# A change to a kernel

A Trainium2 kernel in raw Bass. Each change is traced through the code before it is run; then its result is given, and at the end why.

## The inputs

From the reference program:

~~~python
D_MODEL = 1024
BATCH = 1
SEQ = 256
DEPTH = 1
RNN_WIDTH = 1024
RNN_BLOCKS = 16
RNN_BLOCK_DIM = RNN_WIDTH // RNN_BLOCKS
CONV_WIDTH = 4
LRU_C = 8.0
N_HEADS = 8
HEAD_DIM = 128
ATTN_WIDTH = N_HEADS * HEAD_DIM
ROPE_DIM = HEAD_DIM // 4
ROPE_THETA = 500000.0
MOBA_BLOCK = 256
MOBA_TOPK = 3
Q_CHUNK = 256
N_EXPERTS = 32
TOP_K = 4
D_EXPERT = 1024
SWIGLU_LIMIT = 7.0
SWIGLU_ALPHA = 1.702
EXPERT_ROWS = 256
EPS = 1e-6
NEG = -1e30
kernel_name = 'hybrid_rglru_moba_moe'
_drawn_inputs = setup_inputs
def setup_inputs(seed: int = 0) -> dict:
    key = jax.random.key(seed)
    ks = jax.random.split(key, 21)
    f32 = jnp.float32
    def nrm(k, shape, scale):
        return jax.random.normal(k, shape, f32) * scale
    in_cols = 2 * RNN_WIDTH + 3 * ATTN_WIDTH + 2 * D_MODEL
    u = jax.random.uniform(ks[9], (DEPTH, RNN_WIDTH), f32, minval=0.9, maxval=0.999)
    s_lam = u ** (1.0 / LRU_C)
    return {
        'x': nrm(ks[0], (BATCH, SEQ, D_MODEL), 1.0),
        'norm_mix_g': 1.0 + nrm(ks[1], (DEPTH, D_MODEL), 0.02),
        'w_in': nrm(ks[2], (DEPTH, D_MODEL, in_cols), D_MODEL ** -0.5),
        'conv_w': nrm(ks[3], (DEPTH, CONV_WIDTH, RNN_WIDTH), CONV_WIDTH ** -0.5),
        'conv_b': nrm(ks[4], (DEPTH, RNN_WIDTH), 0.01),
        'lru_wx': nrm(ks[5], (DEPTH, RNN_BLOCKS, RNN_BLOCK_DIM, RNN_BLOCK_DIM), RNN_BLOCK_DIM ** -0.5),
        'lru_bx': nrm(ks[6], (DEPTH, RNN_WIDTH), 0.01),
        'lru_wa': nrm(ks[7], (DEPTH, RNN_BLOCKS, RNN_BLOCK_DIM, RNN_BLOCK_DIM), RNN_BLOCK_DIM ** -0.5),
        'lru_ba': nrm(ks[8], (DEPTH, RNN_WIDTH), 0.01),
        'lru_a_param': jnp.log(s_lam) - jnp.log1p(-s_lam),
        'w_proj_rnn': nrm(ks[10], (DEPTH, RNN_WIDTH, D_MODEL), RNN_WIDTH ** -0.5),
        'w_proj_attn': nrm(ks[11], (DEPTH, ATTN_WIDTH, D_MODEL), ATTN_WIDTH ** -0.5),
        'w_out': nrm(ks[12], (DEPTH, D_MODEL, D_MODEL), D_MODEL ** -0.5),
        'norm_ffn_g': 1.0 + nrm(ks[13], (DEPTH, D_MODEL), 0.02),
        'router_w': nrm(ks[14], (DEPTH, D_MODEL, N_EXPERTS), D_MODEL ** -0.5),
        'router_b': nrm(ks[15], (DEPTH, N_EXPERTS), 0.01),
        'expert_w_gu': nrm(ks[16], (DEPTH, N_EXPERTS, D_MODEL, 2 * D_EXPERT), D_MODEL ** -0.5),
        'expert_b_gu': nrm(ks[17], (DEPTH, N_EXPERTS, 2 * D_EXPERT), 0.01),
        'expert_w_down': nrm(ks[18], (DEPTH, N_EXPERTS, D_EXPERT, D_MODEL), D_EXPERT ** -0.5),
        'expert_b_down': nrm(ks[19], (DEPTH, N_EXPERTS, D_MODEL), 0.01),
        'norm_final_g': 1.0 + nrm(ks[20], (D_MODEL,), 0.02),
    }
def setup_inputs(seed=0):
    import zlib
    import numpy as np
    out = dict(_drawn_inputs(seed))
    spreads = {}
    factors = {'lru_bx': 21.683,
     'lru_ba': 34.255,
     'expert_b_gu': 8.0,
     'expert_b_down': 8.0,
     'norm_final_g': 8.727,
     'router_b': 2.706}
    for name, (base, spread) in spreads.items():
        noise = np.random.default_rng([zlib.crc32(name.encode()), seed]).standard_normal(out[name].shape)
        drawn = base * np.exp(spread * noise) if base else spread * noise
        out[name] = __import__('jax').numpy.asarray(drawn.astype(out[name].dtype))
    for name, factor in factors.items():
        out[name] = (out[name] * factor).astype(out[name].dtype)
    return out
~~~

## The kernel

This version passes the check below. Parts that the changes do not touch are left out, as marked.

~~~python
from contextlib import ExitStack
import numpy as np
import concourse.bass as bass
from concourse import mybir
D = 1024
T = 256
P = 128
KT = D // P
TT = T // P
H = 8
N_E = 32
TOP_K = 4
SLOTS = 64
PASSES = T // SLOTS
PER_PASS = N_E + 1
HALF = D // 2
EPS = 1e-6
NEG = -1e30
ROPE = 32
LRU_C = 8.0
WARM = 36
LIMIT = 7.0
ALPHA = 1.702
# ... lines 24 to 30 stand in the diff
GU_RUN = 2
DN_RUN = 4
def program(nc, x, vecs, rope, w_in, lru_wx, lru_wa, w_proj_rnn, w_proj_attn, w_out,
            router_w, router_b, w_gu, b_gu, w_down, b_down, norm_final_g, out):
    f32, f32r, bf16, i32 = mybir.dt.float32, mybir.dt.float32r, mybir.dt.bfloat16, mybir.dt.int32
    ALU, ACT, AX = mybir.AluOpType, mybir.ActivationFunctionType, mybir.AxisListType
# ... lines 37 to 39 left out
    with ctx:
        def sb(name, shape, dt=f32):
            return ctx.enter_context(nc.sbuf_tensor(name, shape, dt))
        def sem(name):
            return ctx.enter_context(nc.semaphore(name))
# ... lines 45 to 47 left out
        def at(name, kb, shape, dt=f32):
            return nc.alloc_sbuf_tensor_at(name, shape, dt, offset=slab0 + int(kb * KB))
# ... lines 50 to 67 left out
        b96 = at("b96", 176, [96, 2 * D])
        rot = [at("rot_q", 144, [ROPE, H, T]), at("rot_k", 152, [ROPE, H, T])]
        mix_hi, mix_lo = at("mix_hi", 168, [P, KT, T], f32r), at("mix_lo", 176, [P, KT, T], f32r)
        x1T, hn = at("x1T", 184, [P, KT, T]), at("hn", 168, [P, TT, D])
# ... lines 72 to 75 left out
        x_sb = at("x_sb", 160, [P, TT, D])
        gu = [[at(f"gu{par}_{m}", 96 * par + 16 * m, [P, GU_RUN, 2 * D]) for m in range(4)] for par in range(2)]
        dn = [at(f"dn{h}", 64 + 16 * h, [P, DN_RUN, D]) for h in range(2)]
        gfin = at("gfin", 160, [P, D])
        actT = at("actT", 164, [P, 4, P])
        y_sb = at("y_sb", 166, [P, 512])
        g1, l1, act_s = (at(n, 168 + 2 * i, [P, 512]) for i, n in enumerate(("g1", "l1", "act_s")))
        wT = [at(f"wT{i}", 174 + i, [P, T]) for i in range(2)]
        xg = at("xg", 176, [P, 512])
# ... lines 85 to 92 stand in the diff
        sel0 = at("sel0", 203.25, [P, TT, SLOTS])
        lg, rep = at("lg", 181, [P, TT, 36]), at("rep", 181.5, [P, TT, 36])
        mask, ex = at("mask", 182, [P, TT, N_E]), at("ex", 182.25, [P, TT, N_E])
# ... lines 96 to 102 stand in the diff
        rbb = sb("rbb", [P, N_E])
        ident = sb("ident", [P, P])
        tri = sb("tri", [P, P], bf16)
        ones = sb("ones", [P, P], bf16)
        iota = sb("iota", [P, SLOTS])
        ident3 = sb("ident3", [96, N_E + 1], bf16)
# ... lines 109 to 111 left out
        ss3, rstd3 = stat[:, 8:10], stat[:, 10:12]
# ... lines 113 to 121 left out
        cnt_i = sb("cnt_i", [1, 1], i32)
        ps = ctx.enter_context(nc.psum_tensor("ps", [P, 8, 512], f32))
        hn_rows = hn[:, :, :].rearrange("q t (k p) -> q t k p", k=KT)
        x_rows = x_sb[:, :, :].rearrange("q t (p k) -> q t k p", k=KT)
        def by_rows(t):
            return t.rearrange("q (j p) -> q j p", j=DN_RUN)
        def by_columns(t):
            return t.rearrange("q (p j) -> q j p", j=DN_RUN)
        x_landed = [sem(f"x_landed{t}") for t in range(TT)]
        gathered_half, xg_half = sem("gathered_half"), sem("xg_half")
        first_landed, spare_ready = sem("first_landed"), sem("spare_ready")
        w_landed = [sem(f"w_landed{i}") for i in range(LAND)]
        hi_ready, lo_ready, filled, evicted = sem("hi_ready"), sem("lo_ready"), sem("filled"), sem("evicted")
        gu_landed = [[sem(f"gu_landed{p}_{m}") for m in range(4)] for p in range(2)]
        dn_landed = [sem(f"dn_landed{h}") for h in range(2)]
        (vec_landed, rope_landed, wx_landed, wa_landed, b96_landed, rw_landed, rbb_landed,
         bdn_landed, gfin_landed, out_landed) = (sem(n + "_landed") for n in (
# ... lines 139 to 145 stand in the diff
        xT_hi = sem("xT_hi")
        absap_ready, expap_ready, cc_ready = sem("absap_ready"), sem("expap_ready"), sem("cc_ready")
        xc_ready, rope_done = sem("xc_ready"), sem("rope_done")
        gates_filled, gates_read, tanh_done, a_ready = (sem(n) for n in (
            "gates_filled", "gates_read", "tanh_done", "a_ready"))
        zsig_ready, sxc_ready, a2_ready, m2_ready, mult_ready, gelu_ready, hg_ready, hghi_ready, hglo_ready = (
            sem(n) for n in ("zsig_ready", "sxc_ready", "a2_ready", "m2_ready", "mult_ready", "gelu_ready",
                             "hg_ready", "hghi_ready", "hglo_ready"))
        s_filled, negmax_ready, p_exp, p_ready = (sem(n) for n in (
            "s_filled", "negmax_ready", "p_exp", "p_ready"))
        pT_filled, pT_ready, o_filled, ohi_ready, o_ready = (sem(n) for n in (
            "pT_filled", "pT_ready", "o_filled", "ohi_ready", "o_ready"))
        mixr_done, mixsum_ready, mixhi_ready, mix_ready = (sem(n) for n in (
            "mixr_done", "mixsum_ready", "mixhi_ready", "mix_ready"))
        x1_ready, ss2_ready, var2_ready, sd2_ready, rstd2_ready, hn_ready = (sem(n) for n in (
            "x1_ready", "ss2_ready", "var2_ready", "sd2_ready", "rstd2_ready", "hn_ready"))
        x1T_filled, x1T_ready, x1T_last, rw_scaled, sel0_ready = (sem(n) for n in (
            "x1T_filled", "x1T_ready", "x1T_last", "rw_scaled", "sel0_ready"))
        part0_ready, rest_ready, part1_ready, parts_ready = (sem(n) for n in (
            "part0_ready", "rest_ready", "part1_ready", "parts_ready"))
        lg_filled, negm_ready, ex_ready, mask_ready, pos_filled, pos_ready = (sem(n) for n in (
            "lg_filled", "negm_ready", "ex_ready", "mask_ready", "pos_filled", "pos_ready"))
        gates_ready, count_ready, gT_filled, gT_ready, y_opened = (sem(n) for n in (
            "gates_ready", "count_ready", "gT_filled", "gT_ready", "y_opened"))
        sel_ready, gathered, xg_ready = sem("sel_ready"), sem("gathered"), sem("xg_ready")
        gu_used, dn_used, gu_read = sem("gu_used"), sem("dn_used"), sem("gu_read")
# ... lines 172 to 184 stand in the diff
        block = ctx.enter_context(nc.Block())
        @block.sync
        def _(sp):
            for t in range(TT):
                sp.dma_start(x_sb[:, t, :], x[0, t * P:(t + 1) * P, :]).then_inc(x_landed[t], 16)
            sp.dma_start(vec[:, :, :], vecs.rearrange("p (n k) -> p n k", n=N_VEC)).then_inc(vec_landed, 16)
            blocks = [w_in[0, :, c:c + 512] for c in range(0, 7 * D, 512)]
            for w in (w_proj_rnn, w_proj_attn, w_out):
                blocks += [w[0, :, 0:512], w[0, :, 512:1024]]
            def load_gu(row, par, wait, ms=range(4)):
                src = w_gu_rows[ds(row, D), :].rearrange("(p k) n -> p k n", p=P)
                for m in ms:
                    wait(m)
                    sp.dma_start(gu[par][m][:, :, :], src[:, GU_RUN * m:GU_RUN * m + GU_RUN, :]).then_inc(
                        gu_landed[par][m], 16)
            def load_dn(row, wait, hs=range(2)):
                for h in hs:
                    wait(h)
                    src = w_dn_rows[ds(row + h * HALF, HALF), :].rearrange("(p j) n -> p j n", p=P)
                    sp.dma_start(dn[h][:, :, :], src).then_inc(dn_landed[h], 16)
            for u, src in enumerate(blocks):
                if u >= LAND:
                    sp.wait_ge(lo_ready, PIECES * (u - LAND + 1))
                src = src.rearrange("(k p) n -> p k n", p=P)
                if u == 0:
                    sp.dma_start(land[0][:, :, 0:256], src[:, :, 0:256]).then_inc(first_landed, 16)
                    sp.dma_start(land[0][:, :, 256:512], src[:, :, 256:512]).then_inc(w_landed[0], 16)
                else:
                    sp.dma_start(land[u % LAND][:, :, :], src).then_inc(w_landed[u % LAND], 16)
                if u == 1:
# ... lines 215 to 217 left out
                    for w, bd, landed in ((lru_wx, wx_bd, wx_landed), (lru_wa, wa_bd, wa_landed)):
                        for odd in range(2):
                            src = w[0].rearrange("(j o) i k -> o i j k", o=2)[odd]
                            sp.dma_start(bd[64 * odd:64 * odd + 64, :, 64 * odd:64 * odd + 64], src).then_inc(
# ... lines 222 to 225 left out
                    sp.dma_start(rbb[:, :], router_b[0:1, :].to_broadcast([P, N_E])).then_inc(rbb_landed, 16)
                for i, (z, after) in enumerate(((z_q, 7), (z_k, 9))):
                    if u == after:
                        sp.wait_ge(evicted, 4 + (12, 16)[i])
                        for half in range(2):
                            sp.dma_start(rot[i][16 * half:16 * half + 16, :, :],
                                         z[16 * (1 - half):16 * (1 - half) + 16, :, :]).then_inc(rot_landed[i], 16)
                if u == 17:
                    sp.wait_ge(filled, 29)
                    for q in range(4):
                        sp.dma_start(bdn4[32 * q:32 * q + 32, :], b_down[0, :, (q % 2) * HALF:(q % 2 + 1) * HALF]
                                     ).then_inc(bdn_landed, 16)
                if u == 13:
                    load_dn(0, lambda h: sp.wait_ge(hg_ready, 1), [1])
                if u == 15:
                    load_gu(D, 1, lambda m: sp.wait_ge(s_filled, H), [0])
                if u == 16:
                    load_gu(D, 1, lambda m: sp.wait_ge(filled, 28), [1])
            load_dn(0, lambda h: sp.wait_ge(filled, 36), [0])
            load_gu(D, 1, lambda m: sp.wait_ge(filled, 36), [2])
# ... lines 246 to 272 stand in the diff
            def link(ins):
                steps[0] += 1
                ins.then_inc(pool_step, 1)
                pool.wait_ge(pool_step, steps[0])
            link(pool.memset(ident[:, :], 0.0))
            pool.affine_select(out=ident[:, :], in_=ident[:, :], compare_op=ALU.not_equal, fill=1.0, base=0,
# ... lines 279 to 284 left out
            link(pool.memset(ones[:, :], 1.0))
            pool.affine_select(out=tri[:, :], in_=ones[:, :], compare_op=ALU.is_ge, fill=0.0, base=-1,
                               pattern=[[1, P]], channel_multiplier=-1).then_inc(consts_ready, 1)
            with pool.Fori(0, N_BLK // LAND, 1) as it:
                for q in range(PIECES * LAND):
# ... lines 290 to 296 stand in the diff
            for third in range(3):
                ins = pool.affine_select(out=ident3[:, :], in_=ident3[:, :], compare_op=ALU.not_equal, fill=1.0,
                                         base=-32 * third, pattern=[[-1, N_E + 1]], channel_multiplier=1)
                if third < 2:
                    link(ins)
            ins.then_inc(iota_ready, 1)
            pool.wait_ge(y_opened, 1)
            pool.wait_ge(hn_ready, TT)
            pool.dma_start(gfin[:, :], norm_final_g.rearrange("(o n) -> o n", o=1).to_broadcast([P, D])).then_inc(
                gfin_landed, 16)
        @block.tensor
        def _(pe):
            mm = nc.tensor.matmul
            def keep_clock(bank, n):
                for _ in range(n):
                    mm(ps[:, bank, :], ones[:, :], ones[:, :].unsqueeze(1).to_broadcast([P, 4, P]),
# ... lines 313 to 316 left out
            for t in range(TT):
                pe.wait_ge(xs_ready, t + 1)
                for k in range(KT):
                    last = nc.tensor.transpose(ps[:, 4 + k // 2, (k % 2) * T + t * P:(k % 2) * T + (t + 1) * P],
                                               xs[:, t, k * P:(k + 1) * P], ident[:, :])
                    if t == TT - 1 and k % 2 == 1:
                        last.then_inc(xT_filled, 1)
            def transposed(h, bank, src_hi, src_lo, base=0, first=False):
                for c in range(2):
                    b = (2 * h + c) % PIECES
                    to = ps[:, bank, c * T:(c + 1) * T]
# ... lines 328 to 334 left out
                    for k in range(KT):
                        last = mm(to, w_lo[:, b, k, :], src_hi[:, k, :], start=False, stop=k == KT - 1)
                last.then_inc(filled, 1)
            def natural(h, bank, src_hi, src_lo, mixing=False):
                b = (2 * h) % PIECES
                for t in range(TT):
                    to = ps[:, bank, t * T:(t + 1) * T].rearrange("p (c n) -> p c n", c=2)
# ... lines 342 to 352 left out
                    for k in range(early):
                        last = mm(to, src_hi[:, k, rows], w_lo[:, b:b + 2, k, :], start=False, stop=k == KT - 1)
# ... lines 355 to 388 left out
            def transpose_p(i):
# ... lines 390 to 392 left out
                for c in range(3):
                    last = nc.tensor.transpose(ps[:, 6, c * P:(c + 1) * P], s_sb[i % 2][:, c * P:(c + 1) * P],
                                               ident[:, :])
                last.then_inc(pT_filled, 1)
            def times_v(i):
# ... lines 398 to 406 left out
                mm(o[:, P:T], v1, pT[i % 2][:, T:384], start=False, stop=True).then_inc(o_filled, 1)
# ... lines 408 to 431 left out
            def transpose_x1(n):
                pe.wait_ge(x1_ready, n + 1)
                for c in range(2):
                    for t in range(TT):
                        last = nc.tensor.transpose(ps[:, 4 + n, c * T + t * P:c * T + (t + 1) * P],
                                                   x_sb[:, t, (2 * n + c) * P:(2 * n + c + 1) * P], ident[:, :])
                last.then_inc(x1T_filled, 1)
            def logits(n):
# ... lines 440 to 443 left out
                for t in range(TT):
                    for k in (2 * n, 2 * n + 1):
                        last = mm(ps[:, 4 + t, 0:N_E], x1T[:, k, t * P:(t + 1) * P], rw[:, k, :],
                                  start=n == 0 and k == 0, stop=n == 3 and k == KT - 1)
                if n == 3:
                    last.then_inc(lg_filled, 1)
# ... lines 450 to 458 left out
            logits(1)
            logits(2)
            def open_y(t):
                for h in range(2):
                    last = mm(ps[:, 2 * t + h, :], ident[:, :], x_sb[:, t, h * HALF:(h + 1) * HALF],
# ... lines 464 to 470 stand in the diff
            mm(ps[:, 7, N_E:2 * N_E], ones[:, :], maskb[:, 0, :], start=True, stop=False)
            mm(ps[:, 7, N_E:2 * N_E], tri[:, :], maskb[:, 1, :], start=False, stop=True)
            mm(ps[:, 7, 64:96], ones[:, :], maskb[:, 0, :], start=True, stop=False)
            mm(ps[:, 7, 64:96], ones[:, :], maskb[:, 1, :], start=False, stop=True).then_inc(pos_filled, 1)
            keep_clock(3, 3)
            def gather(buf):
                for k in range(KT):
                    for n, (t, q) in enumerate((t, q) for t in range(TT) for q in range(3)):
                        last = mm(ps[:, 6, k * SLOTS:(k + 1) * SLOTS], part[q][:, t, k * P:(k + 1) * P],
                                  sel[buf][:, t, :], start=n == 0, stop=n == 3 * TT - 1)
                last.then_inc(gathered, 1)
            pe.wait_ge(sel0_ready, 1)
            pe.wait_ge(hn_ready, TT)
            for half in range(2):
                if half == 1:
                    pe.wait_ge(count_ready, 1)
                for j in range(4):
                    k = 4 * half + j
                    for t in range(TT):
                        last = mm(ps[:, 6 + half, j * SLOTS:(j + 1) * SLOTS], hn[:, t, k * P:(k + 1) * P],
                                  sel0[:, t, :], start=t == 0, stop=t == TT - 1)
                last.then_inc((gathered_half, gathered)[half], 1)
            pe.wait_ge(bias_ready, 2)
            def add_b_down():
                pe.wait_ge(gates_ready, 1)
                for t in range(TT):
                    last = nc.tensor.transpose(ps[:, 7, t * P:(t + 1) * P], gates4[:, t], ident[:, :])
                last.then_inc(gT_filled, 1)
                pe.wait_ge(gT_ready, 1)
                pe.wait_ge(bdn_landed, 64)
# ... lines 501 to 511 stand in the diff
                    pe.wait_ge(xg_ready, X + (par + 1))
                pe.wait_ge(gu_read, E + (par + 1))
                for c in range(2):
                    for h in range(2):
                        mm(ps[64 * h:64 * h + 64, 4 + c, :], bsel[par][:, :],
                           bias3[:, c * D + h * HALF:c * D + (h + 1) * HALF], start=True, stop=False)
                for m in range(4):
                    pe.wait_ge(gu_landed[par][m], 8 * E + 16)
                    if first and m == 2:
                        pe.wait_ge(xg_ready, 1)
                    for r in range(GU_RUN):
                        k = GU_RUN * m + r
                        for c in range(2):
                            for h in range(2):
                                last = mm(ps[64 * h:64 * h + 64, 4 + c, :], xg[:, k * SLOTS:(k + 1) * SLOTS],
# ... lines 527 to 537 stand in the diff
                gather(1 - par)
                pe.wait_ge(wT_ready, E + (par + 1))
                if meanwhile:
                    meanwhile()
                elif at_once:
# ... lines 543 to 552 stand in the diff
                    combine(1 - par, 1)
                pe.wait_ge(actT_ready, E + (par + 1))
# ... lines 555 to 590 stand in the diff
            act.wait_ge(spare_ready, 1)
            A(spare, spare, ACT.Sqrt)
            for t in range(TT):
                act.wait_ge(x_landed[t], 16)
                A(xc[:, 4 * t:4 * t + 4, :], x_sb[:, t, :].rearrange("p (c t) -> p c t", c=4), ACT.Square,
                  accum_out=ss[:, t:t + 1]).then_inc(ss_ready, 1)
                act.wait_ge(var_ready, t + 1)
                A(rstd[:, t:t + 1], rstd[:, t:t + 1], ACT.Sqrt).then_inc(sd_ready, 1)
            def split_hi(q):
# ... lines 600 to 606 left out
                A(w_hi[:, q % PIECES], land[u % LAND][:, :, (q % PIECES) * P:(q % PIECES + 1) * P],
                  ACT.Copy).then_inc(hi_ready, 1)
            v_quarter = v_sb[:, :, :].rearrange("p t (c n) -> p c t n", c=4)
            def evict(h):
                act.wait_ge(filled, h + 1)
                bank = ps[:, h % 4, :].rearrange("p (c t) -> p c t", c=2)
                if 16 <= h < 20:
                    to = v_quarter[:, h - 16]
                else:
                    z = (z_x, z_gate, z_q, z_k, None, z_gr, z_ga)[h // 4]
                    to = z[:, 2 * (h % 4):2 * (h % 4) + 2, :]
                A(to, bank, ACT.Copy).then_inc(evicted, 1)
# ... lines 619 to 628 left out
            for k in range(KT):
                if k % 2 == 0:
                    act.wait_ge(xT_filled, k // 2 + 1)
                A(x_hi[:, k, :], ps[:, 4 + k // 2, (k % 2) * T:(k % 2 + 1) * T], ACT.Copy,
                  scale=vec[:, V_GMIX, k:k + 1]).then_inc(xT_hi, 1)
# ... lines 634 to 636 left out
            A(spu, spu, ACT.Exp, scale=-1.0).then_inc(expap_ready, 1)
# ... lines 638 to 643 left out
            for j in range(KT):
                act.wait_ge(gates_filled, j + 1)
                A(sx[:, j, :], ps[:, 4 + j % 4, 0:T], ACT.Sigmoid, bias=vec[:, V_BX, j:j + 1])
                A(sa[:, j, :], ps[:, 4 + j % 4, T:2 * T], ACT.Sigmoid, bias=vec[:, V_BA, j:j + 1]).then_inc(
# ... lines 648 to 686 left out
            def keep_o(i):
                act.wait_ge(o_filled, i + 1)
                A(o_hi[:, i, :], ps[:, 7, 0:T], ACT.Copy).then_inc(ohi_ready, 1)
# ... lines 690 to 698 left out
            A(z_gr[:, :, :], z_gr[:, :, :], ACT.Sigmoid).then_inc(zsig_ready, 1)
            turn(28)
            keep_o(H - 1)
            A(z_ga[:, :, :], z_ga[:, :, :], ACT.Sigmoid).then_inc(zsig_ready, 1)
            for h in range(29, 38):
                if h != 35:
                    turn(h)
                if h >= 32 and h < 36:
                    j = h - 32
                    act.wait_ge(mixsum_ready, j + 1)
                    A(mix_hi[:, 2 * j:2 * j + 2, :], z_ga[:, 2 * j:2 * j + 2, :], ACT.Copy).then_inc(mixhi_ready, 1)
# ... lines 710 to 712 left out
            for n in range(4):
# ... lines 714 to 717 left out
                if n < 3:
                    act.wait_ge(x1T_filled, n + 1)
                    act.wait_ge(lo_ready, 4 * N_BLK)
                    A(x1T[:, 2 * n:2 * n + 2, :], ps[:, 4 + n, :].rearrange("p (c t) -> p c t", c=2),
                      ACT.Copy).then_inc(x1T_ready, 1)
            act.wait_ge(var2_ready, 1)
            A(rstd2, rstd2, ACT.Sqrt).then_inc(sd2_ready, 1)
            act.wait_ge(rstd2_ready, 1)
            A(hn_rows[:, 1], x_rows[:, 1], ACT.Copy, scale=rstd2[:, 1:2]).then_inc(hn_ready, 1)
            act.wait_ge(negm_ready, 1)
            for t in range(TT):
                A(ex[:, t, :], lg[:, t, 0:N_E], ACT.Exp, bias=negm[:, t:t + 1]).then_inc(ex_ready, 1)
            act.wait_ge(hn_ready, TT)
            for t in range(TT):
                A(part[0][:, t, :], hn[:, t, :], ACT.Copy).then_inc(part0_ready, 1)
            for t in range(TT):
                act.wait_ge(rest_ready, t + 1)
                A(part[1][:, t, :], hn[:, t, :], ACT.Copy).then_inc(part1_ready, 1)
            A(spare, spare, ACT.Sigmoid)
            def expert(E, par, meanwhile=None):
                act.wait_ge(wT_filled, E + (par + 1))
                A(wT[par][:, :], ps[:, 7, 0:T], ACT.Copy).then_inc(wT_ready, 1)
                act.wait_ge(glu_ready, E + (par + 1))
                A(act_s[:, :], g1[:, :], ACT.Sigmoid, scale=ALPHA).then_inc(sig_ready, 1)
                if meanwhile:
                    meanwhile()
                act.wait_ge(dn_used, 2 * E + 2 * (par + 1))
                A(y_sb[:, :], ps[:, 6, :], ACT.Copy).then_inc(y_ready, 1)
            def keep_gates():
                act.wait_ge(gT_filled, 1)
# ... lines 748 to 768 stand in the diff
            steps = [0]
            def link(ins):
                steps[0] += 1
                ins.then_inc(dve_step, 1)
                dve.wait_ge(dve_step, steps[0])
            def rsqrt_mean(total, r, t, summed, var):
                dve.wait_ge(summed, t + 1)
                V.tensor_scalar(r[:, t:t + 1], total[:, t:t + 1], 1.0 / D, EPS, ALU.mult, ALU.add).then_inc(var, 1)
            def reciprocal_of(r, t, sd):
                dve.wait_ge(sd, t + 1)
                link(V.reciprocal(r[:, t:t + 1], r[:, t:t + 1]))
            V.memset(spare, 1.0).then_inc(spare_ready, 1)
            for t in range(TT):
                rsqrt_mean(ss, rstd, t, ss_ready, var_ready)
                reciprocal_of(rstd, t, sd_ready)
# ... lines 784 to 895 left out
            def bank(b):
# ... lines 897 to 944 left out
            V.tensor_scalar(maskb[:, :, :], rep[:, :, 0:N_E], HIGH, None, ALU.is_equal).then_inc(mask_ready, 1)
            link(V.tensor_scalar(mask[:, :, :], rep[:, :, 0:N_E], HIGH, None, ALU.is_equal))
            dve.wait_ge(pos_filled, 1)
            V.scalar_tensor_tensor(out=pos[:, :, 0:N_E], in0=ps[:, 7, 0:2 * N_E].rearrange("p (t e) -> p t e", t=TT),
                                   scalar=1.0, in1=mask[:, :, :], op0=ALU.add, op1=ALU.mult).then_inc(pos_ready, 1)
            dve.wait_ge(pos_ready, 1)
            dve.wait_ge(iota_ready, 1)
# ... lines 952 to 955 left out
            V.tensor_copy(cnt_i[:, :], cmax).then_inc(count_ready, 1)
# ... lines 957 to 967 left out
            def weigh(buf, e):
# ... lines 969 to 972 left out
                ins.then_inc(sel_ready, 1)
            def build(e, buf):
                V.tensor_copy(bsel[buf][:, :], ident3[:, ds(e, 1)].to_broadcast([96, SLOTS]))
                for t in range(TT):
                    V.tensor_scalar(sel[buf][:, t, :], iota[:, :], pos[:, t, ds(e, 1)], None, ALU.is_equal)
                weigh(buf, e)
            V.memset(stat[:, 30:31], 0.0).then_inc(gu_read, 1)
            def take_tokens():
                V.tensor_tensor(xg[:, :].rearrange("p (k s) -> p k s", k=KT),
                                ps[:, 6, :].rearrange("p (k s) -> p k s", k=KT),
                                vec[:, V_GROW, :].unsqueeze(2).to_broadcast([P, KT, SLOTS]), ALU.mult).then_inc(
                    xg_ready, 1)
            for half in range(2):
                dve.wait_ge((gathered_half, gathered)[half], 1)
                V.tensor_tensor(xg[:, half * 256:(half + 1) * 256].rearrange("p (k s) -> p k s", k=4),
                                ps[:, 6 + half, 0:256].rearrange("p (k s) -> p k s", k=4),
                                vec[:, V_GROW, 4 * half:4 * half + 4].unsqueeze(2).to_broadcast([P, 4, SLOTS]),
                                ALU.mult).then_inc((xg_half, xg_ready)[half], 1)
                if half == 0:
                    dve.wait_ge(gates_ready, 1)
                    weigh(0, 0)
            for t in range(TT):
                dve.wait_ge(part0_ready, t + 1)
                V.tensor_tensor(hn[:, t, :], hn[:, t, :], part[0][:, t, :], ALU.subtract).then_inc(rest_ready, 1)
            for t in range(TT):
# ... lines 998 to 1005 stand in the diff
                dve.wait_ge(gu_read, E + (par + 2))
                V.scalar_tensor_tensor(out=l1[:, :], in0=l1[:, :], scalar=1.0, in1=g1[:, :], op0=ALU.add, op1=ALU.mult).then_inc(
                    t_ready, 1)
# ... lines 1009 to 1039 stand in the diff
    a = {k: np.ascontiguousarray(v) for k, v in inputs.items()}
    rows = [a["norm_mix_g"][0], *a["conv_w"][0], a["conv_b"][0], a["lru_bx"][0], a["lru_ba"][0], a["lru_a_param"][0],
            a["norm_ffn_g"][0], a["norm_ffn_g"][0].reshape(P, KT).T.reshape(D)]
    vecs = np.ascontiguousarray(np.stack(rows).reshape(N_VEC, KT, P).transpose(2, 0, 1).reshape(P, N_VEC * KT))
    half = ROPE // 2
    inv = (500000.0 ** (-np.arange(half, dtype=np.float32) * np.float32(2.0 / ROPE))).astype(np.float32)
# ... lines 1046 to 1063 left out
~~~

## The check

Each version is built for the chip and then run in the instruction-level simulator with its race detector on. The run must end, and the outputs must be finite and agree with the reference within bounds. A version can fail by a data race, a semaphore race, a deadlock, NaN or inf, wrong values, a read of memory that it has not written, or a refusal by the build. The simulator fills memory that was never written with NaN and refuses most reads of bytes that still belong to an earlier tile.

## Change 1, to the kernel above

~~~diff
--- before.py
+++ after.py
@@ -24,7 +24,6 @@
 CONV = 4
 LAND = 2
 N_BLK = 20
-TURN = 8
 PIECES = 4
 LOW, HIGH = -3.0e38, 3.0e38
 V_GMIX, V_CONVW, V_CONVB, V_BX, V_BA, V_AP, V_GFFN, V_GROW, N_VEC = 0, 1, 5, 6, 7, 8, 9, 10, 11
@@ -85,8 +84,9 @@
         sel_g = [at(f"sel_g{i}", 178 + i, [P, TT, P]) for i in range(2)]
         sel = [at(f"sel{i}", 180 + i / 4, [P, TT, SLOTS], bf16) for i in range(2)]
         bsel = [at(f"bsel{i}", 180.5 + i / 8, [96, SLOTS], bf16) for i in range(2)]
-        fin = at("fin", 168, [P, TT, D])
-        squares = at("squares", 176, [P, TT, D])
+        actT_last, y_last = at("actT_last", 176, [P, 4, P]), at("y_last", 170, [P, 512])
+        squares = at("squares", 184, [P, TT, D], bf16)
+        fin = at("fin", 188, [P, TT, D])
         part = [at(f"part{i}", 184 + 4 * i, [P, TT, D], bf16) for i in range(3)]
         bias3 = at("bias3", 196, [96, 2 * D], bf16)
         bdn4, gT4 = at("bdn4", 200, [P, HALF]), at("gT4", 202, [P, T])
@@ -96,7 +96,6 @@
         m8, v8 = at("m8", 182.5, [P, TT, 8]), at("v8", 182.5625, [P, TT, 8])
         maskb = at("maskb", 182.625, [P, TT, N_E], bf16)
         gates4 = at("gates4", 182.75, [P, TT, 4, N_E])
-        zrow = at("zrow", 203, [1, P], bf16)
         gates, pos = sb("gates", [P, TT, N_E + 1]), sb("pos", [P, TT, N_E + 1])
         vec = sb("vec", [P, N_VEC, KT])
         rw = sb("rw", [P, KT, N_E])
@@ -139,7 +138,7 @@
              "vec", "rope", "wx", "wa", "b96", "rw", "rbb", "bdn", "gfin", "out"))
         rot_landed = [sem("rotq_landed"), sem("rotk_landed")]
         consts_ready, bd_zeroed, pool_step = sem("consts_ready"), sem("bd_zeroed"), sem("pool_step")
-        iota_ready, zrow_ready = sem("iota_ready"), sem("zrow_ready")
+        iota_ready = sem("iota_ready")
         bias_ready, dve_step = sem("bias_ready"), sem("dve_step")
         ss_ready, var_ready, sd_ready, xs_ready = (sem(n) for n in ("ss_ready", "var_ready", "sd_ready", "xs_ready"))
         xT_filled, xT_ready = sem("xT_filled"), sem("xT_ready")
@@ -172,13 +171,16 @@
         wT_filled, wT_ready, glu_ready, sig_ready, t_ready, act_ready = (sem(n) for n in (
             "wT_filled", "wT_ready", "glu_ready", "sig_ready", "t_ready", "act_ready"))
         actT_filled, actT_ready, y_ready = sem("actT_filled"), sem("actT_ready"), sem("y_ready")
+        dn_early, y_right, added = sem("dn_early"), sem("y_right"), sem("added")
+        rstd3_ready, fin_left, scaled3 = sem("rstd3_ready"), sem("fin_left"), sem("scaled3")
         moe_done, ss3_ready, var3_ready, sd3_ready, fin_ready = (sem(n) for n in (
             "moe_done", "ss3_ready", "var3_ready", "sd3_ready", "fin_ready"))
         w_gu_rows = w_gu.rearrange("l e k n -> (l e k) n")
         w_dn_rows = w_down.rearrange("l e k n -> (l e k) n")
-        def overflow_passes(eng, body):
+        def most_rows(eng):
             eng.wait_ge(count_ready, 1)
-            most = eng.value_load(cnt_i[0:1, 0:1], min_val=0, max_val=T)
+            return eng.value_load(cnt_i[0:1, 0:1], min_val=0, max_val=T)
+        def overflow_passes(eng, most, body):
             with eng.If(most > SLOTS):
                 with eng.Fori(1, PASSES, 1) as p:
                     body(p)
@@ -246,27 +248,30 @@
             load_gu(D, 1, lambda m: sp.wait_ge(mix_ready, 4), [3])
             load_gu(0, 0, lambda m: sp.wait_ge(lo_ready, 76 + 4 * m), [0, 1])
             load_gu(0, 0, lambda m: sp.wait_ge(filled, 40), [2, 3])
-            def load_pair(E, row):
-                load_gu(row, 0, lambda m: sp.wait_ge(gu_used, 4 * E + (m + 1 - 8)))
-                load_dn(row, lambda h: sp.wait_ge(dn_used, 2 * E + (h + 1 - 2)))
-                load_gu(row + D, 1, lambda m: sp.wait_ge(gu_used, 4 * E + (m + 1 - 4)))
-                load_dn(row + D, lambda h: sp.wait_ge(dn_used, 2 * E + (h + 1)))
-            with sp.Fori(1, TURN, 1) as i:
+            with sp.Fori(1, N_E // 2, 1) as i:
                 load_gu(i * (2 * D), 0, lambda m: sp.wait_ge(gu_used, 4 * (2 * i) + (m + 1 - 8)))
                 load_dn(i * (2 * D) - D, lambda h: sp.wait_ge(dn_used, 4 * i + (h + 1 - 4)))
                 load_gu(i * (2 * D) + D, 1, lambda m: sp.wait_ge(gu_used, 4 * (2 * i) + (m + 1 - 4)))
                 load_dn(i * (2 * D), lambda h: sp.wait_ge(dn_used, 4 * i + (h + 1 - 2)))
-            load_dn((2 * TURN - 1) * D, lambda h: sp.wait_ge(dn_used, 4 * TURN + (h + 1 - 4)))
-            with sp.Fori(TURN, N_E // 2, 1) as i:
-                load_pair(2 * i, i * (2 * D))
+            most = most_rows(sp)
+            load_dn((N_E - 1) * D, lambda h: sp.wait_ge(dn_used, 2 * (N_E - 1) - 1), [0])
+            sp.wait_ge(dn_used, 2 * (N_E - 1))
+            src = w_dn_rows[(N_E - 1) * D + HALF:N_E * D, :].rearrange("(p j) n -> p j n", p=P)
+            sp.dma_start(dn[1][:, 0:2, :], src[:, 0:2, :]).then_inc(dn_early, 16)
+            sp.dma_start(dn[1][:, 2:4, :], src[:, 2:4, :]).then_inc(dn_landed[1], 16)
             def again(p):
                 with sp.Fori(0, N_E // 2, 1) as i:
-                    load_pair(p * N_E + 2 * i, i * (2 * D))
-            overflow_passes(sp, again)
-            for t in range(TT):
-                sp.wait_ge(fin_ready, t + 1)
-                sp.dma_start(out[0, t * P:(t + 1) * P, :], fin[:, t, :]).then_inc(out_landed, 16)
-            sp.wait_ge(out_landed, 16 * TT)
+                    E, row = p * N_E + 2 * i, i * (2 * D)
+                    load_gu(row, 0, lambda m: sp.wait_ge(gu_used, 4 * E + (m + 1 - 8)))
+                    load_dn(row, lambda h: sp.wait_ge(dn_used, 2 * E + (h + 1 - 2)))
+                    load_gu(row + D, 1, lambda m: sp.wait_ge(gu_used, 4 * E + (m + 1 - 4)))
+                    load_dn(row + D, lambda h: sp.wait_ge(dn_used, 2 * E + (h + 1)))
+            overflow_passes(sp, most, again)
+            sp.wait_ge(fin_ready, 1)
+            sp.dma_start(out[0, 0:P, :], fin[:, 0, :]).then_inc(out_landed, 16)
+            sp.wait_ge(fin_ready, 2)
+            sp.dma_start(out[0, P:2 * P, HALF:D], fin[:, 1, HALF:D]).then_inc(out_landed, 16)
+            sp.wait_ge(out_landed, 16 * 3)
         @block.gpsimd
         def _(pool):
             steps = [0]
@@ -290,7 +295,6 @@
                     pool.wait_ge(hi_ready, PIECES * LAND * it + (q + 1))
                     pool.tensor_tensor(w_lo[:, q % PIECES], land[q // PIECES][:, :, (q % PIECES) * P:(q % PIECES + 1) * P],
                                        w_hi[:, q % PIECES].bitcast(f32), ALU.subtract).then_inc(lo_ready, 1)
-            pool.memset(zrow[:, :], 0.0).then_inc(zrow_ready, 1)
             link(pool.iota(iota[:, :], pattern=[[1, SLOTS]], base=1, channel_multiplier=0,
                            allow_small_or_imprecise_dtypes=True))
             link(pool.memset(ident3[:, :], 0.0))
@@ -464,7 +468,6 @@
                               start=True, stop=False)
                 last.then_inc(y_opened, 1)
             logits(3)
-            pe.wait_ge(zrow_ready, 1)
             keep_clock(3, 5)
             pe.wait_ge(mask_ready, 1)
             mm(ps[:, 7, 0:N_E], tri[:, :], maskb[:, 0, :], start=True, stop=True)
@@ -501,11 +504,12 @@
                 for q in range(4):
                     t, rows = q // 2, slice(32 * q, 32 * q + 32)
                     mm(ps[:, q, :], gT4[rows, t * P:(t + 1) * P], bdn4[rows, :], start=False, stop=False)
-            def combine(par, t):
+            def combine(par, t, y=y_sb, stop=False):
                 for h in range(2):
-                    mm(ps[:, 2 * t + h, :], wT[par][64 * h:64 * h + 64, t * P:(t + 1) * P],
-                       y_sb[64 * h:64 * h + 64, :], start=False, stop=False)
-            def expert(E, X, par, meanwhile=None, first=False, at_once=False):
+                    last = mm(ps[:, 2 * t + h, :], wT[par][64 * h:64 * h + 64, t * P:(t + 1) * P],
+                              y[64 * h:64 * h + 64, :], start=False, stop=stop)
+                return last
+            def up(E, X, par, first=False):
                 if first:
                     pe.wait_ge(xg_half, 1)
                 else:
@@ -527,11 +531,27 @@
                                           gu[par][m][:, r, c * D + h * HALF:c * D + (h + 1) * HALF],
                                           start=False, stop=k == KT - 1)
                     last.then_inc(gu_used, 1)
+            def turn_weights(X, par):
                 pe.wait_ge(parts_ready, TT)
                 pe.wait_ge(sel_ready, X + (par + 1))
                 for t in range(TT):
                     last = nc.tensor.transpose(ps[:, 7, t * P:(t + 1) * P], sel_g[par][:, t, :], ident[:, :])
                 last.then_inc(wT_filled, 1)
+            def turn_act(E, par):
+                pe.wait_ge(act_ready, E + (par + 1))
+                for j in range(4):
+                    last = nc.tensor.transpose(ps[:, 7, j * P:(j + 1) * P], act_s[:, j * P:(j + 1) * P], ident[:, :])
+                last.then_inc(actT_filled, 1)
+            def down(half, bank=6, src=actT, js=range(DN_RUN)):
+                for j in js:
+                    for h in range(2):
+                        last = mm(ps[64 * h:64 * h + 64, bank, :], src[:, j, half * SLOTS:(half + 1) * SLOTS],
+                                  dn[half][:, j, h * HALF:(h + 1) * HALF],
+                                  start=half == 0 and j == 0, stop=half == 1 and j == DN_RUN - 1)
+                return last
+            def expert(E, X, par, meanwhile=None, first=False, at_once=False):
+                up(E, X, par, first)
+                turn_weights(X, par)
                 pe.wait_ge(sel_ready, X + (par + 2))
                 if not first:
                     pe.wait_ge(y_ready, E + par)
@@ -543,10 +563,7 @@
                     keep_clock(7, 5)
                 if not (first or at_once):
                     combine(1 - par, 0)
-                pe.wait_ge(act_ready, E + (par + 1))
-                for j in range(4):
-                    last = nc.tensor.transpose(ps[:, 7, j * P:(j + 1) * P], act_s[:, j * P:(j + 1) * P], ident[:, :])
-                last.then_inc(actT_filled, 1)
+                turn_act(E, par)
                 if first or at_once:
                     keep_clock(4, 3)
                 else:
@@ -555,36 +572,59 @@
                 pe.wait_ge(xg_ready, X + (par + 2))
                 for half in range(2):
                     pe.wait_ge(dn_landed[half], 16 * E + 16 * (par + 1))
-                    for j in range(DN_RUN):
-                        for h in range(2):
-                            last = mm(ps[64 * h:64 * h + 64, 6, :], actT[:, j, half * SLOTS:(half + 1) * SLOTS],
-                                      dn[half][:, j, h * HALF:(h + 1) * HALF],
-                                      start=half == 0 and j == 0, stop=half == 1 and j == DN_RUN - 1)
-                    last.then_inc(dn_used, 1)
+                    down(half).then_inc(dn_used, 1)
                 if at_once:
                     pe.wait_ge(y_ready, E + (par + 1))
-                    combine(par, 0)
-                    combine(par, 1)
+                    combine(par, 0, stop=True)
+                    combine(par, 1, stop=True).then_inc(added, 1)
+            def last_two():
+                E = N_E - 2
+                up(E, E, 0)
+                turn_weights(E, 0)
+                pe.wait_ge(sel_ready, E + 2)
+                pe.wait_ge(y_ready, E)
+                gather(1)
+                combine(1, 0)
+                turn_act(E, 0)
+                combine(1, 1)
+                up(E, E, 1)
+                pe.wait_ge(actT_ready, E + 1)
+                turn_weights(E, 1)
+                pe.wait_ge(dn_landed[0], 16 * (E + 1))
+                down(0).then_inc(dn_used, 1)
+                pe.wait_ge(wT_ready, E + 2)
+                turn_act(E, 1)
+                pe.wait_ge(dn_landed[1], 16 * (E + 1))
+                down(1).then_inc(dn_used, 1)
+                pe.wait_ge(y_ready, E + 1)
+                combine(0, 0)
+                pe.wait_ge(actT_ready, E + 2)
+                pe.wait_ge(gu_read, E + 3)
+                pe.wait_ge(dn_landed[0], 16 * (E + 2))
+                down(0, 4, actT_last).then_inc(dn_used, 1)
+                pe.wait_ge(dn_early, 16)
+                down(1, 4, actT_last, range(0, 2))
+                pe.wait_ge(dn_landed[1], 16 * (E + 2))
+                down(1, 4, actT_last, range(2, 4)).then_inc(dn_used, 1)
+                combine(0, 1)
+                pe.wait_ge(y_ready, E + 2)
+                pe.wait_ge(y_right, 1)
+                for t in range(TT):
+                    combine(1, t, y_last, stop=True).then_inc(moe_done, 1)
             expert(0, 0, 0, lambda: (open_y(0), open_y(1)), first=True)
             expert(0, 0, 1, add_b_down)
-            with pe.Fori(1, N_E // 2, 1) as i:
+            most = most_rows(pe)
+            with pe.Fori(1, N_E // 2 - 1, 1) as i:
                 for par in range(2):
                     expert(2 * i, 2 * i, par)
-            pe.wait_ge(y_ready, N_E)
-            combine(1, 0)
-            combine(1, 1)
+            last_two()
             def again(p):
-                pe.wait_ge(sel_ready, PER_PASS * p + 1)
+                pe.wait_ge(sel_ready, PER_PASS * p)
                 gather(0)
                 with pe.Fori(0, N_E // 2, 1) as i:
                     for par in range(2):
-                        expert(p * N_E + 2 * i, p * PER_PASS + 2 * i, par, at_once=True)
-            overflow_passes(pe, again)
-            for b in range(4):
-                last = mm(ps[:, b, :], zrow[0:1, :], ones[0:1, :].unsqueeze(1).to_broadcast([1, 4, P]),
-                          start=False, stop=True)
-                if b % 2 == 1:
-                    last.then_inc(moe_done, 1)
+                        expert(p * N_E + 2 * i, p * PER_PASS + 2 * i - 1, par, at_once=True)
+            overflow_passes(pe, most, again)
         @block.scalar
         def _(act):
             A = nc.scalar.activation
@@ -748,21 +788,37 @@
                 A(gT4[:, :], ps[:, 7, 0:T], ACT.Copy).then_inc(gT_ready, 1)
             expert(0, 0)
             expert(0, 1, keep_gates)
-            with act.Fori(1, N_E // 2, 1) as i:
+            most = most_rows(act)
+            with act.Fori(1, N_E // 2 - 1, 1) as i:
                 for par in range(2):
                     expert(2 * i, par)
+            E = N_E - 2
+            for par in range(2):
+                act.wait_ge(wT_filled, E + par + 1)
+                A(wT[par][:, :], ps[:, 7, 0:T], ACT.Copy).then_inc(wT_ready, 1)
+                act.wait_ge(glu_ready, E + par + 1)
+                A(act_s[:, :], g1[:, :], ACT.Sigmoid, scale=ALPHA).then_inc(sig_ready, 1)
+            act.wait_ge(dn_used, 2 * (E + 1))
+            A(y_sb[:, :], ps[:, 6, :], ACT.Copy).then_inc(y_ready, 1)
+            act.wait_ge(dn_used, 2 * (E + 2))
+            A(y_last[:, 0:T], ps[:, 4, 0:T], ACT.Copy).then_inc(y_ready, 1)
             def again(p):
                 with act.Fori(0, N_E // 2, 1) as i:
                     for par in range(2):
                         expert(p * N_E + 2 * i, par)
-            overflow_passes(act, again)
+                act.wait_ge(added, p * N_E)
+            overflow_passes(act, most, again)
             A(spare, spare, ACT.Sqrt)
             for t in range(TT):
                 act.wait_ge(moe_done, t + 1)
                 A(squares[:, t, :].rearrange("p (h n) -> p h n", h=2), ps[:, 2 * t:2 * t + 2, :], ACT.Square,
                   accum_out=ss3[:, t:t + 1]).then_inc(ss3_ready, 1)
-                act.wait_ge(var3_ready, t + 1)
-                A(rstd3[:, t:t + 1], rstd3[:, t:t + 1], ACT.Sqrt).then_inc(sd3_ready, 1)
+            act.wait_ge(var3_ready, 1)
+            A(rstd3, rstd3, ACT.Sqrt).then_inc(sd3_ready, 1)
+            act.wait_ge(rstd3_ready, 1)
+            A(fin[:, 1, 0:HALF], fin[:, 1, 0:HALF], ACT.Copy, scale=rstd3[:, 1:2]).then_inc(fin_left, 1)
+            act.wait_ge(fin_left, 1)
+            act.dma_start(out[0, P:2 * P, 0:HALF], fin[:, 1, 0:HALF]).then_inc(out_landed, 16)
         @block.vector
         def _(dve):
             V = nc.vector
@@ -998,8 +1054,7 @@
                 dve.wait_ge(part1_ready, t + 1)
                 V.tensor_tensor(part[2][:, t, :], hn[:, t, :], part[1][:, t, :], ALU.subtract).then_inc(parts_ready, 1)
             dve.wait_ge(parts_ready, TT)
-            def expert(E, X, e, par):
-                build(e + (par + 1), 1 - par)
+            def activation(E, par):
                 dve.wait_ge(gu_used, 4 * E + 4 * (par + 1))
                 V.tensor_scalar(by_rows(g1[:, :]), by_columns(ps[:, 4, :]), LIMIT, None, ALU.min).then_inc(glu_ready, 1)
                 V.tensor_scalar(by_rows(l1[:, :]), by_columns(ps[:, 5, :]), LIMIT, -LIMIT, ALU.min, ALU.max).then_inc(gu_read, 1)
@@ -1009,31 +1064,51 @@
                 dve.wait_ge(t_ready, E + (par + 1))
                 dve.wait_ge(sig_ready, E + (par + 1))
                 V.tensor_tensor(act_s[:, :], l1[:, :], act_s[:, :], ALU.mult).then_inc(act_ready, 1)
+            def keep_actT(E, par, to=actT):
+                dve.wait_ge(actT_filled, E + (par + 1))
+                V.tensor_copy(to[:, :, :], ps[:, 7, :].rearrange("p (j s) -> p j s", j=4)).then_inc(actT_ready, 1)
+            def expert(E, X, e, par):
+                build(e + (par + 1), 1 - par)
+                activation(E, par)
                 dve.wait_ge(gathered, X + (par + 2))
                 take_tokens()
-                dve.wait_ge(actT_filled, E + (par + 1))
-                V.tensor_copy(actT[:, :, :], ps[:, 7, :].rearrange("p (j s) -> p j s", j=4)).then_inc(actT_ready, 1)
-            with dve.Fori(0, N_E // 2, 1) as i:
+                keep_actT(E, par)
+            for par in range(2):
+                expert(0, 0, 0, par)
+            most = most_rows(dve)
+            with dve.Fori(1, N_E // 2 - 1, 1) as i:
                 for par in range(2):
                     expert(2 * i, 2 * i, 2 * i, par)
+            E = N_E - 2
+            expert(E, E, E, 0)
+            activation(E, 1)
+            keep_actT(E, 1, actT_last)
+            dve.wait_ge(dn_used, 2 * (E + 2))
+            V.tensor_copy(y_last[:, T:2 * T], ps[:, 4, T:2 * T]).then_inc(y_right, 1)
             def again(p):
                 V.tensor_scalar(pos[:, :, :], pos[:, :, :], -float(SLOTS), None, ALU.add).then_inc(pos_ready, 1)
                 dve.wait_ge(pos_ready, p + 1)
                 build(0, 0)
-                dve.wait_ge(gathered, PER_PASS * p + 1)
+                dve.wait_ge(gathered, PER_PASS * p)
                 take_tokens()
                 with dve.Fori(0, N_E // 2, 1) as i:
                     for par in range(2):
-                        expert(p * N_E + 2 * i, p * PER_PASS + 2 * i, 2 * i, par)
-            overflow_passes(dve, again)
+                        expert(p * N_E + 2 * i, p * PER_PASS + 2 * i - 1, 2 * i, par)
+                dve.wait_ge(added, p * N_E)
+            overflow_passes(dve, most, again)
             dve.wait_ge(gfin_landed, 16)
             for t in range(TT):
-                rsqrt_mean(ss3, rstd3, t, ss3_ready, var3_ready)
-                reciprocal_of(rstd3, t, sd3_ready)
-                V.scalar_tensor_tensor(out=fin[:, t, :].rearrange("p (h n) -> p h n", h=2),
-                                       in0=ps[:, 2 * t:2 * t + 2, :], scalar=rstd3[:, t:t + 1],
-                                       in1=gfin[:, :].rearrange("p (h n) -> p h n", h=2),
-                                       op0=ALU.mult, op1=ALU.mult).then_inc(fin_ready, 1)
+                dve.wait_ge(moe_done, t + 1)
+                V.tensor_tensor(fin[:, t, :].rearrange("p (h n) -> p h n", h=2), ps[:, 2 * t:2 * t + 2, :],
+                                gfin[:, :].rearrange("p (h n) -> p h n", h=2), ALU.mult).then_inc(scaled3, 1)
+            dve.wait_ge(ss3_ready, TT)
+            V.tensor_scalar(rstd3, ss3, 1.0 / D, EPS, ALU.mult, ALU.add).then_inc(var3_ready, 1)
+            dve.wait_ge(scaled3, TT)
+            dve.wait_ge(sd3_ready, 1)
+            V.reciprocal(rstd3, rstd3).then_inc(rstd3_ready, 1)
+            dve.wait_ge(rstd3_ready, 1)
+            V.tensor_scalar(fin[:, 0, :], fin[:, 0, :], rstd3[:, 0:1], None, ALU.mult).then_inc(fin_ready, 1)
+            V.tensor_scalar(fin[:, 1, HALF:D], fin[:, 1, HALF:D], rstd3[:, 1:2], None, ALU.mult).then_inc(fin_ready, 1)
 def kernel(**inputs):
     import concourse.bacc as bacc
     from concourse.bass_utils import run_bass_kernel_spmd as run
~~~

### Trace

1. The diff, hunk by hunk.
- `TURN`, `zrow`, `zrow_ready` go, with the GpSimd memset and its PE wait.
- New buffers: `actT_last` (176), `y_last` (170), `squares` bf16 at 184, `fin` at 188.
- New semaphores: `dn_early`, `y_right`, `added`, `rstd3_ready`, `fin_left`, `scaled3`.
- `most_rows` is split from `overflow_passes`; `cnt_i` is loaded earlier on SP, PE, ACT, DVE.
- SP: one loop to i=15; expert 31's `dn[1]` in two DMAs; output in three DMAs, one from ACT.
- PE: `expert` is cut into `up`, `turn_weights`, `turn_act`, `down`; `last_two` handles experts 30 and 31 (banks 4 to 7, combines into 0 to 3); the `zrow` closing matmuls go.
- ACT, DVE: experts 30 and 31 are unrolled; the final norm is reordered, reading banks 0 to 3.

2. Layout in KiB per partition: `y_last` 170 to 172 is `l1`; `actT_last` 176 to 178 is `xg`; `squares` (2·1024·2 bytes) 184 to 188 is `part0`; `fin` (8 KiB) 188 to 196 is `part1` and `part2`. All lie inside ranges already allocated.

3. Does `actT_last` overwrite `xg` while PE still reads it? The last reader is `up(30,30,1)`. On DVE `activation(E, 1)` waits `gu_used >= 4*30+8 = 128`, the last increment of that `up`, ahead of `keep_actT(E, 1, actT_last)`. That wait closes it. PE reads `actT_last` after `actT_ready >= 32`, which that copy raises.

4. Does `y_last` overwrite `l1` early? DVE's last read of `l1` raises `act_ready` to 32. `turn_act(E,1)` waits for 32, the later matmuls raise `dn_used` to 64, and both writers of `y_last` wait `dn_used >= 2*(E+2) = 64`. The chain orders it. `part` is last read by `gather(1)` in `last_two`, before the matmuls that raise `moe_done`, which the writers of `squares` and `fin` wait on.

5. SP counts. At i=15, `load_gu(960·32...)` is better written as rows 30·D and 31·D: waits are `gu_used >= 113..116` (expert 28 ends at 116) and `117..120` (expert 29). `dn` for 29 waits 57, 58; for 30 waits 59, 60. Expert 31: half 0 waits 61, half 1 waits 62, which are the two `down` increments of expert 30. PE then waits `dn_landed[0] >= 512` (32 loads), `dn_early >= 16` for rows 0:2, and `dn_landed[1] >= 512` for rows 2:4. Counts agree and no wait is circular.

6. `last_two` against DVE and ACT.
- `up(30,30,0)`: `xg_ready >= 31`, `gu_read >= 31`, raised during expert 29.
- `sel_ready >= 32` comes from `build(31, 1)`; `gathered` becomes 32, and DVE waits `X + 2 = 32`.
- `up(30,30,1)`: `xg_ready >= 32`, `gu_read >= 32`, both from DVE's `expert(E,E,E,0)`.
- ACT order: wT copy 30, sigmoid 30, wT copy 31, sigmoid 31, `y_sb`, `y_last`. Sigmoid 31 needs `glu_ready` 32, after `gu_used` 128, which PE gives before any wait on ACT's later work. No cycle.

7. Bank 7. The `wT_ready` wait of `expert` is missing before `combine(1,0)` and `turn_act(E,0)`. Is the wT copy of expert 30 ordered before `turn_act` overwrites the bank? `turn_act` waits `act_ready >= 31`, which follows `sig_ready` 31, raised by the sigmoid queued behind that copy; the Trainium skill page "PSUM — Partial Sum Buffer" gives ScalarE a strict FIFO queue. That chain is the only order here. `turn_weights(E,1)` follows `actT_ready >= 31`; `turn_act(E,1)` follows `wT_ready >= 32`. Both have direct waits.

8. `wT[1]` is rewritten after `wT_filled` 32, raised by transposes issued after `combine(1,1)`. Sigmoid 31 rewrites `act_s` after `glu_ready` 32, which follows `up(E,E,1)`, issued after `turn_act(E,0)`. Bank 6 for `down(0)` is free: `up(E,E,1)` waited `xg_ready` 32, raised by `take_tokens`. Bank 4 for expert 31's `down` follows `gu_read >= 33`. All are closed by waits.

9. Bank 4 evacuation of expert 31. Two readers:
- ACT: `act.wait_ge(dn_used, 2 * (E + 2))`, then `A(y_last[:, 0:T], ps[:, 4, 0:T], ACT.Copy)`.
- DVE: `dve.wait_ge(dn_used, 2 * (E + 2))`, then `V.tensor_copy(y_last[:, T:2 * T], ps[:, 4, T:2 * T])`.
Both are released by the same increment, `dn_used` reaching 64. Does either wait for the other? `y_ready` 32 and `y_right` 1 are waited on only by PE. Both reads cover all 128 partitions of bank 4, columns 0:256 and 256:512. The PSUM page states that two different engines on one bank and quadrant collide, a ScalarE read with a VectorE read included, even at disjoint columns, and that colliding readers mostly get wrong data. In the earlier version bank 6 was emptied by ACT alone. Nothing orders these two accesses: a PSUM bank conflict.

10. Final norm, banks 0 to 3. ACT: `act.wait_ge(moe_done, t + 1)`, then Square of `ps[:, 2 * t:2 * t + 2, :]`. DVE: `dve.wait_ge(moe_done, t + 1)`, then `tensor_tensor` from the same banks. The removed `rsqrt_mean(ss3, ...)` carried the wait on `ss3_ready` that put DVE's read behind ACT's; now `dve.wait_ge(ss3_ready, TT)` stands after both reads. For t=0 banks 0 and 1, for t=1 banks 2 and 3, are read by two engines from one trigger. A second unordered pair, on the same columns this time.

11. Remaining places. `fin[:, 1, 0:HALF]` is scaled by ACT after `rstd3_ready`, which follows `scaled3 >= 2`; its DMA waits `fin_left`. DVE writes the other columns. `out_landed` totals 48 from three DMAs and SP waits for 48. `most_rows` waits `count_ready`, raised before the experts start. Without `zrow`, `stop=True` moves to `combine(1, t, y_last)`; all four banks get it. `keep_clock` uses only `ones`. The overflow passes run only if an expert has more than 64 rows; the mean is 256·4/32 = 32, and the first pass's indices (`sel_ready >= 33`, `gathered >= 33`, X = 32) match the one build dropped from the main pass. The first `activation` lines and `weigh` are partly left out.

12. Weighing. Counts close and no deadlock appears. Two pairs of PSUM reads by ScalarE and VectorE share a bank with no order on any schedule: bank 4 at `dn_used` 64 (step 9), met first, then banks 0 to 3 at `moe_done` (step 10). Both are read against read, so a pass remains possible if the detector weighs only writes; by the hardware rule they are bank conflicts. The forecast is a data race, reported at the bank 4 evacuation.

Verdict before the run: it fails with a data race (chance of passing: 35 in 100).

### Result

The version failed with a data race.

~~~text
PsumBankConflict: PSUM bank conflict (core 0): Activation READ(ps) and the earlier DVE READ(ps) both use PSUM bank 4, partitions 0-31, and nothing orders them: the earlier instruction is DVE instruction #582 and engine Activation is only synchronized with DVE instructions through #581.
Prior Instruction I-4861 : DVE TensorCopy wait:S[dn_used]>=64 out=[dt.float32@y_last_115_set+256:[[512, 128], [1, 256]]] in=[dt.float32@ps_set+2304:[[4096, 128], [1, 256]]]  update:S[y_right]++1
Current Instruction I-4204 : ACT Activation wait:S[dn_used]>=64 out=[dt.float32@y_last_115_set:[[512, 128], [1, 256]]] in=[dt.float32@ps_set+2048:[[4096, 128], [1, 256]], 0, 1, 0] func=ActivationFunctionType.Copy  update:S[y_ready]++1
~~~

## Trying a fix

Step 9 found it: the `y_ready` copy and DVE's `y_right` copy both start at `dn_used` 64 on bank 4. DVE must wait for `y_ready` 32. Step 10's pair on banks 0 to 3 needs the same cure: DVE follows ACT's `ss3_ready`.

~~~diff
--- before.py
+++ after.py
@@ -1084,5 +1084,5 @@
             activation(E, 1)
             keep_actT(E, 1, actT_last)
-            dve.wait_ge(dn_used, 2 * (E + 2))
+            dve.wait_ge(y_ready, E + 2)
             V.tensor_copy(y_last[:, T:2 * T], ps[:, 4, T:2 * T]).then_inc(y_right, 1)
             def again(p):
@@ -1099,5 +1099,5 @@
             dve.wait_ge(gfin_landed, 16)
             for t in range(TT):
-                dve.wait_ge(moe_done, t + 1)
+                dve.wait_ge(ss3_ready, t + 1)
                 V.tensor_tensor(fin[:, t, :].rearrange("p (h n) -> p h n", h=2), ps[:, 2 * t:2 * t + 2, :],
                                 gfin[:, :].rearrange("p (h n) -> p h n", h=2), ALU.mult).then_inc(scaled3, 1)
~~~

`y_ready` reaches 32 only with ACT's bank 4 copy, itself behind `dn_used` 64, so DVE keeps its order after PE. Each `ss3_ready` follows ACT's Square on that pair of banks and `moe_done` before it. ACT waits for neither later DVE read, so no cycle forms. Both orders now pass through ACT, which the detector has to carry onward. The closing code was not reached before, so another hidden fault is the main risk; a pass is likely. Chance of passing: 84 in 100.

The patched version passed the check.

The patched version passes, which confirms the bank 4 cause; it was not run on a chip. The `ss3_ready` hunk was not tested alone. The patch cures: the halves of bank 4 are copied in turn, and each VectorE multiply follows the Square on its banks, so those overlaps go. "DVE must wait" is too strong: ACT could wait on `y_right`. "ACT waits for neither" is false: later waits on `moe_done` and `rstd3_ready` follow those reads, without a cycle.

## Why change 1 failed

The deciding rule is in the Trainium skill's "PSUM — Partial Sum Buffer": two engines are kept apart per bank and quadrant, even when both only read. Before the change one reader emptied the last expert's bank, and `rsqrt_mean` held VectorE's final reads back.

By that page a run on a chip would be harmed when the reads overlap: it would end with status 1004, and the colliding reads would mostly return wrong data.

The trace in hindsight. Step 9 decided it. Step 11 is wrong to say that lines of `activation` are left out: the diff and the kernel together print all of it, and only `weigh` has lines missing. Step 12 doubted whether the detector "weighs only writes"; the message reports READ against READ and settles that. Step 10's conflict on banks 0 to 3 was never seen to fail alone: the failing run stopped earlier, and the patched version orders both pairs. Step 11 gave the mean of 32 rows and not the largest count, checked the indices of the first overflow pass only, and rested on left-out lines of `weigh` and `keep_clock`. Step 4's last read of `part` holds only without an overflow pass: in one, `gather` reads `part` again, and the waits on `added` put the writes of `squares` and `fin` after it. Step 7's order through the ScalarE queue drew no report in the passing run, which settles nothing about the chip.

To carry over. When a change splits a PSUM evacuation between ScalarE and VectorE, or moves a read ahead of a wait, check that no two of TensorE, ScalarE and VectorE touch the same bank and quadrant without an order that semaphores carry between them, directly or through another engine. Disjoint columns and read-only access do not make it safe.
